# A change to a kernel

A Trainium2 kernel in Tile. Each change is traced through the code before it is run; then its result is given, and at the end why.

## The inputs

From the reference program:

~~~python
D_MODEL = 1024
BATCH = 1
SEQ = 512
DEPTH = 2
N_A_LAYERS = DEPTH // 2
N_B_LAYERS = DEPTH - N_A_LAYERS
SSM_GROUP = 16
SSM_GROUPS = D_MODEL // SSM_GROUP
SSM_STATE = 64
DT_MIN = 1e-3
DT_MAX = 1e-1
HEAD_DIM = 64
N_HEADS = D_MODEL // HEAD_DIM
DILATED_BRANCHES = ((128, 1), (512, 4), (2048, 16))
N_BRANCHES = len(DILATED_BRANCHES)
BRANCH_WIDTH = N_HEADS * HEAD_DIM
Q_WIDTH = N_BRANCHES * BRANCH_WIDTH
D_FF = 4 * D_MODEL
BLOCK = 128
EPS = 1e-6
NEG = -1e30
kernel_name = "yoco_s5_dilated_attn_hybrid"
_drawn_inputs = setup_inputs
def setup_inputs(seed: int = 0) -> dict:
    key = jax.random.key(seed)
    ks = jax.random.split(key, 24)
    f32 = jnp.float32
    def nrm(k, shape, std):
        return jax.random.normal(k, shape, f32) * std
    n_idx = jnp.arange(SSM_STATE, dtype=f32)
    gp = (N_A_LAYERS, SSM_GROUPS, SSM_STATE)
    return {
        "x": nrm(ks[0], (BATCH, SEQ, D_MODEL), 1.0),
        "c": nrm(ks[1], (BATCH, D_MODEL), 1.0),
        "ln_g": 1.0 + nrm(ks[2], (DEPTH, 2, D_MODEL), 0.02),
        "ada_w": nrm(ks[3], (DEPTH, 2, D_MODEL, 3 * D_MODEL), 0.5 * D_MODEL ** -0.5),
        "ada_b": nrm(ks[4], (DEPTH, 2, 3 * D_MODEL), 0.02),
        "ssm_lam_re": -0.5 + nrm(ks[5], gp, 0.01),
        "ssm_lam_im": math.pi * n_idx + nrm(ks[6], gp, 0.01),
        "ssm_log_dt": jax.random.uniform(ks[7], (N_A_LAYERS, SSM_GROUPS), f32, math.log(DT_MIN), math.log(DT_MAX)),
        "ssm_b_re": nrm(ks[8], gp + (SSM_GROUP,), (2 * SSM_GROUP) ** -0.5),
        "ssm_b_im": nrm(ks[9], gp + (SSM_GROUP,), (2 * SSM_GROUP) ** -0.5),
        "ssm_c_re": nrm(ks[10], (N_A_LAYERS, SSM_GROUPS, SSM_GROUP, SSM_STATE), 0.5),
        "ssm_c_im": nrm(ks[11], (N_A_LAYERS, SSM_GROUPS, SSM_GROUP, SSM_STATE), 0.5),
        "ssm_d": nrm(ks[12], (N_A_LAYERS, D_MODEL), 1.0),
        "ssm_w_glu": nrm(ks[13], (N_A_LAYERS, D_MODEL, 2 * D_MODEL), D_MODEL ** -0.5),
        "kv_g": 1.0 + nrm(ks[14], (D_MODEL,), 0.02),
        "kv_ada_w": nrm(ks[15], (D_MODEL, 2 * D_MODEL), 0.5 * D_MODEL ** -0.5),
        "kv_ada_b": nrm(ks[16], (2 * D_MODEL,), 0.02),
        "w_kv": nrm(ks[17], (D_MODEL, 2 * Q_WIDTH), D_MODEL ** -0.5),
        "attn_w_q": nrm(ks[18], (N_B_LAYERS, D_MODEL, Q_WIDTH), D_MODEL ** -0.5),
        "attn_w_o": nrm(ks[19], (N_B_LAYERS, BRANCH_WIDTH, D_MODEL), BRANCH_WIDTH ** -0.5),
        "mlp_w1": nrm(ks[20], (DEPTH, D_MODEL, D_FF), D_MODEL ** -0.5),
        "mlp_w2": nrm(ks[21], (DEPTH, D_FF, D_MODEL), D_FF ** -0.5),
        "final_g": 1.0 + nrm(ks[22], (D_MODEL,), 0.02),
    }
def setup_inputs(seed=0):
    import zlib
    import numpy as np
    out = dict(_drawn_inputs(seed))
    spreads = {}
    factors = {'ln_g': 4.254, 'ssm_lam_re': 8.0, 'kv_g': 8.0, 'kv_ada_b': 8.0, 'final_g': 2.835}
    for name, (base, spread) in spreads.items():
        noise = np.random.default_rng([zlib.crc32(name.encode()), seed]).standard_normal(out[name].shape)
        drawn = base * np.exp(spread * noise) if base else spread * noise
        out[name] = __import__('jax').numpy.asarray(drawn.astype(out[name].dtype))
    for name, factor in factors.items():
        out[name] = (out[name] * factor).astype(out[name].dtype)
    return out
~~~

## The kernel

This version passes the check below. Parts that the changes do not touch are left out, as marked.

~~~python
import math
from contextlib import ExitStack, contextmanager
import concourse.bass as bass
import concourse.tile as tile
from concourse import mybir
from concourse._compat import with_exitstack
F32 = mybir.dt.float32
F32R = mybir.dt.float32r
AF = mybir.ActivationFunctionType
ALU = mybir.AluOpType
P = 128
D = 1024
KT = D // P
T = 512
FF = 4 * D
L = 8
NC = T // L
GI = 32
EPS = 1e-6
MAGIC = 1.5 * 2.0 ** 23
TWO_PI_1 = 6.28125
TWO_PI_2 = 0.0019350051879882812
TWO_PI_3 = 2.0 * math.pi - TWO_PI_1 - TWO_PI_2
NEG = -1e30
C_ID = 0
C_ONE = 128
C_SWAP = 256
C_DK = 384
C_SG = 416
C_REP = 418
C_MSK = 546
C_BLK = 562
C_MOD = 566
C_N = 598
HALF = [slice(0, T // 2), slice(T // 2, T)]
M_W = [64 * (qb + 1) + (256 if qb else 128) for qb in range(4)]
# ... lines 37 to 69 left out
class Trunk:
    def __init__(self, ctx, tc, a, out):
        self.tc, self.nc, self.a, self.out = tc, tc.nc, a, out
        self.dbg = {}
        self.sb = ctx.enter_context(tc.tile_pool(name="sb", bufs=1))
        self.ps = ctx.enter_context(tc.tile_pool(name="ps", bufs=1, space=bass.MemoryType.PSUM))
        self.dram = ctx.enter_context(tc.tile_pool(name="dr", bufs=1, space=bass.MemoryType.DRAM))
        self.n = 0
    def t(self, shape, tag, bufs=1, dt=F32):
        self.n += 1
        return self.sb.tile(shape, dt, name=f"{tag}_{self.n}", tag=tag, bufs=bufs)
    def w(self, shape, dt=F32):
        return self.t(shape, "W", 13, dt)
    def hid(self, shape, dt=F32):
        return self.t(shape, "hid", 4, dt)
    def mm_ps(self):
        self.n += 1
        return self.ps.tile([P, 512], F32, name=f"mm{self.n}", tag="mm", bufs=4)
    def aux_ps(self):
        self.n += 1
        return self.ps.tile([P, 512], F32, name=f"aux{self.n}", tag="aux", bufs=4)
    def setup(self):
        nc, a = self.nc, self.a
        self.cst = self.t([P, C_N], "cst")
        nc.sync.dma_start(self.cst, a["cst"])
        self.ident = self.cst[:, C_ID:C_ID + P]
        self.ones = self.cst[:, C_ONE:C_ONE + P]
        self.swap = self.cst[:, C_SWAP:C_SWAP + P]
        self.eps = self.t([P, 1], "eps")
        nc.vector.memset(self.eps, EPS)
        crow = self.t([KT, P], "vnat0")
        nc.sync.dma_start(crow, a["c"][0].rearrange("(k p) -> k p", p=P))
        pt = self.aux_ps()
        nc.tensor.transpose(pt[:, 0:KT], crow, self.ident[0:KT, 0:KT])
        ex = self.t([P, KT], "cex")
        nc.scalar.activation(ex, pt[:, 0:KT], AF.Exp, scale=-1.0)
        nc.vector.tensor_scalar(ex, ex, 1.0, None, ALU.add)
        nc.vector.reciprocal(ex, ex)
        self.cs = self.t([P, KT], "cs")
        nc.vector.tensor_tensor(self.cs, pt[:, 0:KT], ex, ALU.mult)
        self.cb = self.t([P, KT, 32], "aacc")
        nc.gpsimd.tensor_copy(self.cb, self.cs.unsqueeze(2).broadcast_to([P, KT, 32]))
# ... lines 112 to 127 left out
    def vectors(self):
        nc = self.nc
        self.vec = {}
        for gi, (grp, n, nat) in enumerate(self.vec_rows):
            pt = self.aux_ps()
            nc.tensor.transpose(pt[:, 0:n], nat, self.ident[0:n, 0:n])
            col = self.t([P, n], f"vcol{gi}")
            nc.scalar.copy(col, pt[:, 0:n])
            o = 0
            for name, _, m in grp:
                self.vec[name] = col[:, o:o + m]
                o += m
    def load_x(self):
        nc, a = self.nc, self.a
        xn = [self.hid([P, 4, 512]) for _ in range(2)]
        xv = a["x"][0].rearrange("(c i l) (s f) -> i s c l f", i=2, l=4, s=2)
        for i in range(2):
            for s in range(2):
                nc.sync.dma_start(xn[i][s * 64:(s + 1) * 64], xv[i, s])
        self.x_nat = xn
        self.h = [self.t([P, T], f"h{k}") for k in range(KT)]
    def norm_x(self):
        nc = self.nc
        xn = self.x_nat
        ss = self.t([P, L], "ss")
        junk = self.t([P, 512], "sqs")
        for l in range(L):
            nc.scalar.activation(junk, xn[l // 4][:, l % 4], AF.Square, accum_out=ss[:, l:l + 1])
        pt = self.aux_ps()
        nc.tensor.matmul(pt[:, 0:L], self.swap, ss, start=True, stop=True)
        self.rs = self.t([P, L], "rs")
        nc.scalar.activation(self.rs, pt[:, 0:L], AF.Sqrt, bias=self.eps, scale=1.0 / D)
        self.xg = [self.w([P, 16, L, 16]) for _ in range(2)]
    def scale_x(self, hf):
        for l in range(L):
            self.nc.scalar.activation(self.xg[hf][:, :, l], self.x_nat[l // 4][:, l % 4, hf * 256:(hf + 1) * 256]
                                      .rearrange("p (g c) -> p g c", c=16), AF.Identity, scale=self.rs[:, l:l + 1])
    def transpose_x(self, fts):
        nc = self.nc
        for ft in fts:
            for hb in range(2):
                pt = self.mm_ps().rearrange("p (r s c) -> p r s c", r=4, s=2)
                for r in range(4):
                    nc.tensor.transpose(pt[:, r], self.x_nat[hb][:, r, ft * P:(ft + 1) * P], self.ident)
                for s in range(2):
                    hv = self.h[ft + 4 * s].rearrange("p (c l) -> p l c", l=L)
                    nc.scalar.copy(hv[:, hb * 4:hb * 4 + 4], pt[:, :, s, :])
    def skip(self):
        nc = self.nc
        pt = self.aux_ps()
        nc.tensor.transpose(pt[0:32, 0:64], self.dn.rearrange("g e c -> g (e c)"), self.ident[0:64, 0:64])
        self.dT = self.t([32, 64], "dT")
        nc.scalar.copy(self.dT, pt[0:32, 0:64])
# ... lines 181 to 193 left out
    def ada_load(self, fts):
# ... lines 195 to 208 left out
        return tiles
    def ada_dot(self, pa, tiles, ks):
        nc = self.nc
        n = tiles[0].shape[-1]
        for k in ks:
            for j in range(4):
                nc.tensor.matmul(pa[j * 32:(j + 1) * 32, 0:n], self.cb[:, k], tiles[k][:, j // 2, j % 2],
                                 start=(k == 0), stop=(k == KT - 1), tile_position=(0, j * 32))
    def ada_first(self, fts, pa):
        nc = self.nc
        nf = len(fts)
# ... lines 220 to 238 left out
        for i, ft in enumerate(fts):
            self.mod[ft] = m[:, :, i]
        def finish():
            nc.vector.tensor_copy(m.rearrange("p i f s g -> p (i f s g)"), pm[:, 0:ng * 6])
            nc.vector.scalar_tensor_tensor(m[:, 1], m[:, 1], 1.0, m[:, 2], ALU.add, ALU.mult)
        return finish
    def ssm_in_tr(self, ft):
        nc = self.nc
        self.unit[ft] = self.unit[ft] or {}
        self.unit[ft]["ups"] = []
        xg = self.xg[ft // 2]
        for hb in range(2):
            pt = self.mm_ps().rearrange("p (g x) -> p g x", g=4)
            for j in range(4):
                g = ft % 2 * 8 + hb * 4 + j
                nc.tensor.transpose(pt[:, j], xg[:, g].rearrange("p l c -> p (l c)"), self.ident)
            self.unit[ft]["ups"].append(pt)
    def ssm_in(self, ft):
        nc = self.nc
        u = self.unit[ft]
        ut = u["uu"][:, 0]
        for hb, pt in enumerate(u["ups"]):
            sh, g = [self.mod[ft][:, i, :, hb * 4:hb * 4 + 4].rearrange("p s g -> p g s")
                     .unsqueeze(3).broadcast_to([P, 4, 2, NC]) for i in range(2)]
            uv = ut[:, hb * 4:hb * 4 + 4].rearrange("p g (s c) -> p g s c", s=2)
            nc.vector.tensor_tensor(uv, pt.rearrange("p g (s c) -> p g s c", s=2), g, ALU.mult)
            nc.vector.tensor_tensor(uv, uv, sh, ALU.add)
    def cmul(self, eng, outr, outi, ar, ai, br, bi, t1, t2):
        eng.tensor_tensor(outr, ar, br, ALU.mult)
        eng.tensor_tensor(t1, ai, bi, ALU.mult)
        eng.tensor_tensor(outi, ar, bi, ALU.mult)
        eng.tensor_tensor(t2, ai, br, ALU.mult)
        eng.tensor_tensor(outr, outr, t1, ALU.subtract)
        eng.tensor_tensor(outi, outi, t2, ALU.add)
    def pinned(self, *only):
        @contextmanager
        def cm():
            start = self.here()
            yield
            self.pin(start, *only)
        return cm()
    def here(self):
        return len(self.nc.cur_bb.bb.instructions)
    def pin(self, start, *only):
        nc = self.nc
        last = {}
        engines = [e.engine for e in only or (nc.tensor, nc.scalar, nc.vector, nc.gpsimd)]
        for i in nc.cur_bb.bb.instructions[start:]:
            if i.engine not in engines:
                continue
            if i.engine in last:
                self.after(i, last[i.engine])
            last[i.engine] = i
    def ssm_params(self):
        nc, a = self.nc, self.a
        v = nc.vector
        G = 64
# ... lines 296 to 324 left out
        def two(y):
            return y.unsqueeze(1).broadcast_to([G, 2, G])
# ... lines 327 to 332 left out
        for cst in (TWO_PI_1, TWO_PI_2, TWO_PI_3):
# ... lines 334 to 379 left out
    def ssm_powers(self):
# ... lines 381 to 383 left out
        G = 64
# ... lines 385 to 426 left out
        def grow(n, o, m):
            br = er[:, :, n:n + 1].broadcast_to([P, GI, m])
            bi = ei[:, :, n:n + 1].broadcast_to([P, GI, m])
            a, b = slice(o, o + m), slice(n + o, n + o + m)
            self.cmul(v, er[:, :, b], ei[:, :, b], er[:, :, a], ei[:, :, a], br, bi, ew[:, 0, :, 0:m], ew[:, 1, :, 0:m])
# ... lines 432 to 437 left out
    def pw4(self, i, ft, s, n):
        g = s * GI + ft * 8
        return self.pw[i][:, 0:n, g:g + 8].rearrange("p l g -> p g l").unsqueeze(3).broadcast_to([P, 8, n, 16])
    def ch4(self, x, i, ft, s, n):
        g = s * GI + ft * 8
        return x[:, i, g:g + 8].unsqueeze(2).broadcast_to([P, 8, n, 16])
    def ssm_p_tiles(self, ft):
        u = self.unit[ft] = self.unit[ft] or {}
        u["pp"] = self.w([P, 16, 8, 16])
        u["pT"] = self.w([P, 16, P])
        u["zs"] = self.w([P, 4, 8, NC])
        u["uu"] = (self.w if ft < 2 else self.hid)([P, 2, 8, P])
    def ssm_p(self, ft, s, eng):
        u = self.unit[ft]
        pp = u["pp"][:, s * 8:s * 8 + 8]
        tp = u["zs"][:, 2 * s:2 * s + 2].rearrange("p i g c -> p (i g c)").rearrange("p (g l c) -> p g l c", g=8, c=16)
        eng.tensor_tensor(pp, self.pw4(2, ft, s, 8), self.ch4(self.bT, 0, ft, s, 8), ALU.mult)
        eng.tensor_tensor(tp, self.pw4(3, ft, s, 8), self.ch4(self.bT, 1, ft, s, 8), ALU.mult)
        eng.tensor_tensor(pp, pp, tp, ALU.add)
    def ssm_p_tr(self, ft, s):
        nc = self.nc
        u = self.unit[ft]
        for hb in (2 * s, 2 * s + 1):
            pt = self.aux_ps().rearrange("p (g x) -> p g x", g=4)
            for j in range(4):
                nc.tensor.transpose(pt[:, j], u["pp"][:, hb * 4 + j].rearrange("p l c -> p (l c)"), self.ident)
            nc.scalar.copy(u["pT"][:, hb * 4:hb * 4 + 4], pt)
# ... lines 465 to 510 left out
    def ssm_k_copy(self, ft):
        nc = self.nc
        u = self.unit[ft]
        pk = u["pk"]
        mt = u["mt"] = self.mt[ft % 2]
        for a_ in range(4):
            z0 = 2 * a_ * 16
            ar = slice(a_ * 32, (a_ + 1) * 32)
            for q_ in range(4):
                nc.scalar.copy(mt[ar, q_, :, z0:], pk[q_ * 32:(q_ + 1) * 32, :, 0:P - z0])
# ... lines 521 to 535 left out
    def ssm_scan(self, ft, eng):
# ... lines 537 to 555 left out
        S = u["S"] = u["zs"][:, 0:2].rearrange("p i g c -> p (i g c)").rearrange("p (g s c) -> p g s c", s=2, c=NC)
# ... lines 557 to 586 left out
    def ssm_out_tr(self, ft):
# ... lines 588 to 598 left out
        for s in range(2):
            nc.scalar.copy(uz[:, 2 * s], z[s])
            self.z[ft + 4 * s] = (uz[:, 2 * s], uz[:, 2 * s + 1])
        def finish():
            for s in range(2):
                nc.vector.tensor_tensor(uz[:, 2 * s + 1], z[s], uz[:, 2 * s].bitcast(F32), ALU.subtract)
        return finish
    def next_weights(self, depth=3):
        while self.stream and len(self.ready) <= depth:
            self.ready.append(self.weights(self.stream.pop(0)))
        return self.ready.pop(0)
    def weight_stream(self):
        a = self.a
        w = a["ssm_w_glu"][0]
        s = [[w[:, ob * P:(ob + 1) * P], w[:, D + ob * P:D + (ob + 1) * P]] for ob in range(KT)]
        for layer in range(2):
            w1, w2 = a["mlp_w1"][layer], a["mlp_w2"][layer]
            for q in range(4):
                s += [[w1[:, q * D + c * 256:q * D + c * 256 + 256]] for c in range(4)]
                s += [[w2[q * D:(q + 1) * D, c * 256:c * 256 + 256]] for c in range(4)]
            if layer == 0:
                wk, wq, wo = a["w_kv"], a["attn_w_q"][0], a["attn_w_o"][0]
                for pair in range(KT):
                    if pair % 2 == 0:
                        s += [[wk[:, 3 * D + b * D + pair * P:3 * D + b * D + pair * P + 256]] for b in range(3)]
                    s += [[w_[:, b * D + pair * P:b * D + pair * P + P] for w_ in (wk, wq)] for b in range(3)]
                s += [[wo[:, c * 256:c * 256 + 256]] for c in range(4)]
        return s
    def weights(self, aps):
# ... lines 628 to 634 left out
        wh = self.w([P, KT, 256], F32R)
        wl = self.w([P, KT, 256], F32R)
        for i in range(2):
            ks = slice(i * 4, i * 4 + 4)
            nc.scalar.copy(wh[:, ks], raw[:, ks])
            nc.vector.tensor_tensor(wl[:, ks], raw[:, ks], wh[:, ks].bitcast(F32), ALU.subtract)
        return wh, wl
    def linear(self, w, u, outs, order=range(KT)):
        for i, o in enumerate(outs):
            for _ in self.linear_steps([x[:, :, i * P:(i + 1) * P] for x in w], u, o, order):
                pass
    def linear_steps(self, w, u, o, order=range(KT), stop=True, start=True):
        nc = self.nc
        wh, wl = w
        for k in order:
            uh, ul = u[k]
            nc.tensor.matmul(o, wh[:, k], uh, start=(start and k == order[0]), stop=False)
            nc.tensor.matmul(o, wh[:, k], ul, start=False, stop=False)
            nc.tensor.matmul(o, wl[:, k], uh, start=False, stop=(stop and k == order[-1]))
            yield
    def side(self, n):
        ends, self.ends = self.ends, []
        for _ in range(min(n, len(self.jobs))):
            self.ends.append(self.jobs.pop(0)())
        if not self.jobs:
            ends, self.ends = ends + self.ends, []
        for end in ends:
            end()
    def after(self, i, j):
        self.tc.add_manual_dep(
            i, j.name, mybir.DependencyInfo(mybir.DependencyClass.NoSync, mybir.DependencyReason.DATA), reason="order")
    def h_add(self, k, src, gate, stats, cs=slice(0, T)):
        nc = self.nc
        self.mark = nc.vector.scalar_tensor_tensor(self.h[k][:, cs], src[:, cs], gate[:, k:k + 1], self.h[k][:, cs],
                                                   ALU.mult, ALU.add).ins
        if stats:
            self.square(k, cs)
    def square(self, k, cs):
        nc = self.nc
        if k == KT - 1:
            self.sq_last = self.t([P, T // 2], "aacc")
            nc.scalar.activation(self.sq_last, self.h[k][:, cs], AF.Square)
            return
        if k == 0:
            self.sq = self.t([P, T], "sqs")
        t = self.t([P, T], "sg", 2) if k else self.sq
        nc.scalar.activation(t[:, cs], self.h[k][:, cs], AF.Square)
        if k:
            nc.vector.tensor_tensor(self.sq[:, cs], self.sq[:, cs], t[:, cs], ALU.add)
    def last_pair(self, wts, u, post):
        ps = [self.mm_ps(), self.mm_ps()]
        self.pin_start = self.here()
        for half in range(2):
            cs = HALF[half]
            uc = [(x[:, cs], y[:, cs]) for x, y in u]
            for j in range(2):
                for k, _ in enumerate(self.linear_steps(wts[j], uc, ps[j][:, cs])):
                    if half and j and k in (0, 4):
                        self.pump()
                post(j, ps, cs)
            self.pending += self.rstd(half)
    def pair(self, wt):
        return [[x[:, :, j * P:(j + 1) * P] for x in wt] for j in range(2)]
    def pump(self):
        if self.pending:
            self.pending.pop(0)()
    def pumped(self):
        while self.pending:
            self.pump()
        self.pin(self.pin_start, self.nc.tensor)
    def glu(self, gate):
        nc = self.nc
        u = [self.z[k] for k in range(KT)]
        def post(ob, ps, sg, cs=slice(0, T)):
            nc.vector.tensor_tensor(sg[:, cs], ps[:, cs], sg[:, cs], ALU.mult)
            self.h_add(ob, sg, gate, True, cs)
        def sigmoid(pg, tag="sg"):
            sg = self.t([P, T], tag, 2)
            nc.scalar.activation(sg, pg, AF.Sigmoid)
            return sg
        for ob in range(KT - 2):
            wt = self.next_weights(1 if ob < 2 else 3)
            ps = [self.mm_ps(), self.mm_ps()]
            self.linear(wt, u, ps, (0, 4, 1, 5, 2, 6, 3, 7))
            post(ob, ps[0], sigmoid(ps[1]))
            self.side(2)
        wt = [self.next_weights(), self.next_weights()]
        sg = []
        for w in wt:
            pg = self.mm_ps()
            self.linear([x[:, :, P:] for x in w], u, [pg])
            sg.append(sigmoid(pg, "rstd"))
        self.last_pair([[x[:, :, 0:P] for x in w] for w in wt], u,
                       lambda j, ps, cs: post(KT - 2 + j, ps[j], sg[j], cs))
    def rstd(self, half):
        nc = self.nc
        pa = self.aux_ps()
        sq = (self.sq[:, HALF[half]], self.sq_last)
        r = self.rcol[half] = self.t([P, 2], "rcol", 2)
        self.r[half] = pa[:, 0:256]
        def columns():
            for tb in range(2):
                for i, x in enumerate(sq):
                    nc.tensor.matmul(pa[:, 256 + tb:257 + tb], x[:, tb * P:(tb + 1) * P], self.ones[:, 0:1],
                                     start=(i == 0), stop=(i == 1))
            nc.scalar.activation(r, pa[:, 256:258], AF.Sqrt, bias=self.eps, scale=1.0 / D)
            nc.vector.reciprocal(r, r)
        def spread():
            for tb in range(2):
                nc.tensor.matmul(pa[:, tb * P:(tb + 1) * P], r[:, tb:tb + 1].broadcast_to([P, P]), self.ident,
                                 start=True, stop=True)
        return [columns] if self.columns_only else [columns, spread]
    def gain(self, g, scale, tag):
        o = self.t([P, KT], tag)
        self.nc.vector.scalar_tensor_tensor(o, scale, 1.0, g, ALU.add, ALU.mult)
        return o
    def u_parts(self, tiles):
        return [(tiles[k % 4][:, k // 4 * 2], tiles[k % 4][:, k // 4 * 2 + 1]) for k in range(KT)]
    def modulate(self, g, shift, u, half, share=False):
        nc = self.nc
        cs = HALF[half]
        for k in range(KT):
            if k % 2 == 0:
                t2 = self.t([P, 2, T // 2], "rstd" if k % 4 else "sg", 2)
            t = t2[:, k % 2]
            uh, ul = [x[:, cs] for x in u[k]]
            nc.vector.scalar_tensor_tensor(t, self.h[k][:, cs], g[:, k:k + 1], self.r[half], ALU.mult, ALU.mult)
            if share and k % 2:
                nc.scalar.activation(t, t, AF.Identity, bias=shift[:, k:k + 1])
                nc.scalar.copy(uh, t)
                nc.gpsimd.tensor_tensor(ul, t, uh.bitcast(F32), ALU.subtract)
                continue
            nc.scalar.activation(uh, t, AF.Identity, bias=shift[:, k:k + 1])
            nc.vector.scalar_tensor_tensor(ul, t, shift[:, k:k + 1], uh.bitcast(F32), ALU.add, ALU.subtract)
    def uz_tiles(self):
        return [self.t([P, 4, T], f"uz{k}", dt=F32R) for k in range(4)]
    def hid_tiles(self):
        return [self.hid([P, 4, T], F32R) for _ in range(4)]
    def mlp(self, layer, ada, gate):
        nc = self.nc
        lng = self.vec["ln_g"][:, (layer * 2 + 1) * 8:(layer * 2 + 2) * 8]
        g = self.gain(lng, ada[:, 8:16], f"gm{layer}")
        u = self.u_parts(self.hid_tiles())
        for q in range(4):
            hu = self.u_parts(self.uz_tiles())
            def act(f, ps):
                rl = self.t([P, T], "sg", 2)
                nc.scalar.activation(rl, ps, AF.Relu)
                nc.scalar.activation(hu[f][0], rl, AF.Square)
                nc.vector.tensor_tensor(rl, rl, rl, ALU.mult)
                nc.vector.tensor_tensor(hu[f][1], rl, hu[f][0].bitcast(F32), ALU.subtract)
            if q == 0:
                wt = [self.next_weights(), self.next_weights()]
                ps = [self.mm_ps(), self.mm_ps(), self.aux_ps(), self.aux_ps()]
                for half in range(2):
                    cs = HALF[half]
                    self.modulate(g, ada[:, 0:8], u, half)
                    uc = [(x[:, cs], y[:, cs]) for x, y in u]
                    steps = [self.linear_steps([x[:, :, i % 2 * P:i % 2 * P + P] for x in wt[i // 2]], uc, ps[i][:, cs])
                             for i in range(4)]
                    for k in range(KT):
                        for st in steps:
                            next(st)
                        if k:
                            self.pump()
                    if half == 0:
                        self.pumped()
                for i in range(4):
                    act(i, ps[i])
                self.side(3)
            for c in range(2 if q == 0 else 0, 4):
                wt = self.next_weights()
                ps = [self.mm_ps(), self.mm_ps()]
                self.linear(wt, u, ps)
                for j in range(2):
                    act(c * 2 + j, ps[j])
                self.side(1)
            for c in range(4):
                wt = self.next_weights()
                if q == 3 and c == 3:
                    self.last_pair(self.pair(wt), hu, lambda j, ps, cs: self.h_add(6 + j, ps[j], gate, True, cs))
                    continue
                ps = [self.mm_ps(), self.mm_ps()]
                self.linear(wt, hu, ps)
                for j in range(2):
                    self.h_add(c * 2 + j, ps[j], gate, q == 3)
                self.side(2 if c < 2 and q < 3 else 1)
    def masks(self):
        nc = self.nc
        self.msk = self.t([P, sum(M_W)], "bz", dt=mybir.dt.bfloat16)
        m = self.w([P, sum(M_W)])
        nc.sync.dma_start(m, self.a["msk"])
        nc.gpsimd.tensor_copy(self.msk, m)
    def attn_scores(self, pair, u, kq):
# ... lines 829 to 831 left out
        W = M_W[qb]
# ... lines 833 to 835 left out
        nc.tensor.matmul(ps[:, 2 * n:2 * n + P], q1[rows, qb * P:(qb + 1) * P], k1[rows, qb * P:(qb + 1) * P],
                         start=True, stop=True)
        if qb:
            nc.tensor.matmul(ps[:, 2 * n + P:2 * n + 2 * P], q1[rows, qb * P:(qb + 1) * P],
                             k1[rows, (qb - 1) * P:qb * P], start=True, stop=True)
        for b in (1, 2):
            kb, q_b = kq[b]
            kv_ = kb.rearrange("p (j r) -> p r j", r=4)
            qv = q_b.rearrange("p (j r) -> p r j", r=4)
            for r in range(4):
                nc.tensor.matmul(ps[r * 32:(r + 1) * 32, (b - 1) * n:b * n], qv[rows, r, qb * 32:(qb + 1) * 32],
                                 kv_[rows, r, 0:n], start=True, stop=True, tile_position=(e * 64, r * 32))
        o = sum(M_W[:qb])
        st = self.t([P, 4], "st", 4)
        nc.vector.tensor_tensor_reduce(ps[:, 0:W], ps[:, 0:W], self.msk[:, o:o + W], 1.0, -3e38,
                                       ALU.add, ALU.max, st[:, 0:1])
        nc.vector.tensor_scalar(st[:, 1:2], st[:, 0:1], -0.125, None, ALU.mult)
        p = self.t([P, T], "sg", 2)
        nc.scalar.activation(p[:, 0:W], ps[:, 0:W], AF.Exp, bias=st[:, 1:2], scale=0.125, accum_out=st[:, 2:3])
        nc.vector.reciprocal(st[:, 3:4], st[:, 2:3])
        return p, st
    def attn_turn(self, u, p, pt):
# ... lines 858 to 873 left out
    def attn_out(self, pair, u, pt, st, v, po, on):
# ... lines 875 to 879 left out
        oc = po[:, u * 64:u * 64 + 64]
        nc.tensor.matmul(oc, pt[:, 2], v[0][:, qb, vc], start=True, stop=False)
        if qb:
            nc.tensor.matmul(oc, pt[:, 3], v[0][:, qb - 1, vc], start=False, stop=False)
        for b in (1, 2):
            for r in range(4):
                rows = slice(r * 32, r * 32 + 32)
                nc.tensor.matmul(oc[rows], pt[0:n, b - 1, rows], v[b][0:n, r, vc],
                                 start=False, stop=(b == 2), tile_position=(0, r * 32))
        nc.vector.tensor_scalar(on[:, e * 64:e * 64 + 64], oc, st[:, 3:4], None, ALU.mult)
    def attention(self, adaq, adakv, gate):
        nc, a = self.nc, self.a
        gk = self.gain(self.vec["kv_g"], adakv[:, 8:16], "gk")
        gq = self.gain(self.vec["ln_g"][:, 16:24], adaq[:, 8:16], "gq")
        ukv, uq = self.u_parts(self.hid_tiles()), self.u_parts(self.uz_tiles())
        self.modulate(gk, adakv[:, 0:8], ukv, 0, True)
        hs = self.dram.tile([KT, P, T], F32, name="h_spill")
        for k in range(KT):
            nc.sync.dma_start(hs[k], self.h[k])
        ow = [None] * KT
        kqs, vs, oparts = [None] * KT, [None] * 4, []
        def proj_v(quad):
            vs[quad] = []
            for b in range(3):
                wt = self.next_weights(2)
                n = quad * 3 + b
                if n % 2 == 0:
                    self.v2 = self.w([P, 2, 4, 256])
                vt = self.v2[:, n % 2]
                for half in range(2):
                    ps = self.mm_ps().rearrange("p (t n) -> p t n", t=2)
                    first = n == 0
                    order = [(j, k) for j in range(2) for k in range(KT)]
                    if first:
                        order = [(j, k) for k in range(KT) for j in range(2)]
                    if first and half:
                        self.modulate(gk, adakv[:, 0:8], ukv, 1, True)
                    for j, k in order:
                        if first and not half and j == 0 and k in (3, 5):
                            self.pump()
                        tb = half * 2 + j
                        us = []
                        for x in ukv[k]:
                            us.append(x[:, tb * P:(tb + 1) * P] if b == 0 else
                                      x.rearrange("p (j r) -> p r j", r=4)[:, tb])
                        wh, wl = wt[0][:, k], wt[1][:, k]
                        nc.tensor.matmul(ps[:, j], us[0], wh, start=(k == 0 and not (first and j)), stop=False)
                        nc.tensor.matmul(ps[:, j], us[0], wl, start=False, stop=False)
                        nc.tensor.matmul(ps[:, j], us[1], wh, start=False,
                                         stop=(k == KT - 1 and not (first and j == 0)))
                        yield 0.327
                    nc.scalar.copy(vt[:, half * 2:half * 2 + 2], ps)
                    if first and half:
                        for i in range(2):
                            self.modulate(gq, adaq[:, 0:8], uq, i)
                vs[quad].append(vt)
        def proj_kq(pair):
            ta = self.w([P, 4, T])
            tb_ = self.w([P, 4, T])
            kq = [(ta[:, 0], ta[:, 1]), (ta[:, 2], ta[:, 3]), (tb_[:, 0], tb_[:, 1])]
            for b in range(3):
                wt = self.next_weights(2)
                for i, u in enumerate((ukv, uq)):
                    ps = self.mm_ps()
                    for _ in self.linear_steps((wt[0][:, :, i * P:i * P + P], wt[1][:, :, i * P:i * P + P]), u, ps):
                        yield 0.64
                    if i == 0:
                        nc.scalar.copy(kq[b][0], ps)
                    elif b == 0:
                        nc.vector.tensor_copy(kq[b][1].rearrange("p (b r i) -> p b i r", b=4, r=4),
                                              ps.rearrange("p (b i r) -> p b i r", b=4, r=4))
                    else:
                        nc.vector.tensor_copy(kq[b][1], ps)
            kqs[pair] = (kq, [tb_[:, 2], tb_[:, 3]])
        uo = []
        def split_o(k):
            if not uo:
                self.uo_tiles = self.uz_tiles()
            oh, ol = [self.uo_tiles[k % 4][:, k // 4 * 2 + i] for i in range(2)]
            nc.scalar.copy(oh, ow[k])
            nc.vector.tensor_tensor(ol, ow[k], oh.bitcast(F32), ALU.subtract)
            uo.append((oh, ol))
        def out_part():
            while ow[KT - 2] is None:
                yield None
            for k in range(KT - 1):
                split_o(k)
            for c in range(2):
                wt = self.next_weights(2)
                for j in range(2 - c):
                    ps = self.mm_ps()
                    w = (wt[0][:, :, j * P:j * P + P], wt[1][:, :, j * P:j * P + P])
                    for _ in self.linear_steps(w, uo, ps, range(KT - 1), False):
                        yield 0.64
                    oparts.append((w, ps))
                if c == 1:
                    oparts.append(((wt[0][:, :, P:], wt[1][:, :, P:]), None))
        def feed():
            for pair in range(KT):
                if pair % 2 == 0:
                    yield from proj_v(pair // 2)
                yield from proj_kq(pair)
            yield from out_part()
        steps = feed()
        state = [0.0]
        def fill(t):
            state[0] += t
            while state[0] > 0:
                c = next(steps, None)
                if c is None:
                    state[0] = 0.0
                    return
                state[0] -= c
        KQ, V = 6 * 8 * 0.64, 12 * 8 * 0.327
# ... lines 994 to 1019 left out
                        def turn_back(qb=u // 2, on=on, po=po, pair=pair):
                            nc.tensor.transpose(po[:, qb * P:(qb + 1) * P], on, self.ident)
                            if qb == 3:
                                o = ow[pair] = self.t([P, T], f"h{pair}")
                                nc.vector.tensor_copy(o.rearrange("p (b i r) -> p b r i", b=4, r=4),
                                                      po.rearrange("p (b r i) -> p b r i", b=4, r=4))
# ... lines 1026 to 1045 left out
    def final(self):
# ... lines 1047 to 1053 left out
        for half in range(2):
            cs = HALF[half]
            for k in range(KT):
                nc.scalar.activation(f[k][:, cs], self.h[k][:, cs], AF.Identity, scale=g[:, k:k + 1])
            for tb in range(2):
                ts = slice((half * 2 + tb) * P, (half * 2 + tb + 1) * P)
                o = self.w([P, D])
                for hf in range(2):
                    pt = self.aux_ps()
                    if hf:
                        self.pump()
                    for k in range(4):
                        nc.tensor.transpose(pt[:, k * P:(k + 1) * P], f[hf * 4 + k][:, ts], self.ident)
                    ov = o[:, hf * 512:(hf + 1) * 512]
                    r = self.rcol[half][:, tb:tb + 1]
                    if hf:
                        nc.scalar.activation(ov, pt, AF.Identity, scale=r)
                    else:
                        nc.vector.tensor_scalar(ov, pt, r, None, ALU.mult)
                nc.sync.dma_start(self.out[0, ts], o)
    def ada_jobs(self, w, ncols, b, tag, shared=()):
        nc = self.nc
        nk = ncols // P
        o = self.t([P, nk], tag)
        part = self.t([P, nk * 4], "apart", 2)
        def job(c0):
            raw = self.w([P, KT, 256])
            nc.sync.dma_start(raw, w[:, c0:c0 + 256].rearrange("(k p) n -> p k n", p=P))
            if c0 // 256 % 4 in shared:
                for k in range(KT):
                    nc.scalar.activation(raw[:, k], raw[:, k], AF.Identity, scale=self.cs[:, k:k + 1])
                for n in (4, 2, 1):
                    nc.gpsimd.tensor_tensor(raw[:, 0:n], raw[:, 0:n], raw[:, n:2 * n], ALU.add)
                acc, tr = raw[:, 0], raw[:, 1]
            else:
                acc, tr = self.t([P, 256], "aacc"), raw[:, 0]
                nc.vector.tensor_scalar(acc, raw[:, 0], self.cs[:, 0:1], None, ALU.mult)
                for k in range(1, KT):
                    nc.vector.scalar_tensor_tensor(acc, raw[:, k], self.cs[:, k:k + 1], acc, ALU.mult, ALU.add)
            def tail():
                i = nc.vector.transpose(tr, acc)
                if tr is not raw[:, 0] and self.mark is not None:
                    self.after(i.ins, self.mark)
                nc.vector.tensor_reduce(part[:, c0 // 32:c0 // 32 + 8], tr.rearrange("p (n i) -> p n i", i=32),
                                        mybir.AxisListType.X, ALU.add)
                if c0 + 256 == ncols:
                    finish()
            return tail
        def finish():
            pa = self.aux_ps()
            pv = part.rearrange("p (k c) -> p c k", c=4)
            for c in range(4):
                nc.tensor.matmul(pa[c * 32:(c + 1) * 32, 0:nk], self.cst[:, C_MOD:C_MOD + 32], pv[:, c],
                                 start=True, stop=True, tile_position=(0, c * 32))
            nc.vector.tensor_tensor(o, pa[:, 0:nk], b, ALU.add)
        for c0 in range(0, ncols, 256):
            self.jobs.append(lambda c0=c0: job(c0))
        return o
    def ssm(self, pool, dve):
        self.mod = [None] * 4
        self.vectors_load()
        w0 = self.ada_load([0])
        w1 = self.ada_load([1, 2, 3])
        d0, d1 = self.aux_ps(), self.aux_ps()
        powers = self.ssm_powers()
        next(powers)
        self.ada_dot(d0, w0, range(KT))
        next(powers)
        self.norm_x()
        self.vectors()
        self.skip()
        self.spread_vectors()
        self.nc.vector.reciprocal(self.rs, self.rs)
        mod_end = self.ada_first([0], d0)
        self.scale_x(0)
        self.transpose_x([0, 1])
        self.ada_dot(d1, w1, range(0, 3))
        for _ in powers:
# ... lines 1132 to 1140 left out
        for n in range(4):
# ... lines 1142 to 1153 left out
            if n:
                end = self.ssm_out_tr(n - 1)
            self.ssm_k(n)
            if n < 3:
# ... lines 1158 to 1164 left out
            else:
                end()
            if n < 3:
                self.ssm_p_tr(n + 1, 1)
            self.ssm_k_copy(n)
            if n == 0:
                self.scale_x(1)
        self.ssm_out(3)
        self.ssm_out_tr(3)()
    def run(self):
        nc, a = self.nc, self.a
        stop = getattr(self, "stop", None)
        self.jobs, self.ends, self.mark, self.pending = [], [], None, []
        self.r, self.rcol, self.columns_only = [None] * 2, [None] * 2, False
        self.stream, self.ready = self.weight_stream(), []
        self.setup()
        self.z = [None] * KT
        self.unit = [None] * 4
        pool, dve = nc.gpsimd, nc.vector
        self.ssm_params()
        with self.pinned():
            self.ssm(pool, dve)
        ab = self.vec["ada_b"]
        def ada(n, gate):
            c0, c1 = (2, 3) if gate else (0, 2)
            return self.ada_jobs(a["ada_w"][n // 2, n % 2][:, c0 * D:c1 * D], (c1 - c0) * D,
                                 ab[:, n * 24 + c0 * 8:n * 24 + c1 * 8], f"ada{n}{c0}")
        gates = [ada(0, True)]
        self.side(4)
        ada1 = ada(1, False)
        self.glu(gates[0])
        if stop == "h1":
            return
        self.side(len(self.jobs))
        gates.append(ada(1, True))
        adakv = self.ada_jobs(a["kv_ada_w"], 2 * D, self.vec["kv_b"], "adakv")
        ada2 = ada(2, False)
        gates.append(ada(2, True))
        ada3 = ada(3, False)
        gates.append(ada(3, True))
        self.mlp(0, ada1, gates[1])
        if stop == "h2":
            return
        self.side(len(self.jobs))
        self.masks()
        self.attention(ada2, adakv, gates[2])
        if stop == "h3":
            return
        self.columns_only = True
        self.mlp(1, ada3, gates[3])
        if stop == "h4":
            return
        self.final()
@with_exitstack
def trunk_kernel(ctx, tc, a, out):
    Trunk(ctx, tc, a, out).run()
_INS = ["x", "c", "ln_g", "ada_w", "ada_b", "ssm_lam_re", "ssm_lam_im", "ssm_log_dt", "ssm_b_re", "ssm_b_im",
        "ssm_c_re", "ssm_c_im", "ssm_d", "ssm_w_glu", "kv_g", "kv_ada_w", "kv_ada_b", "w_kv",
        "attn_w_q", "attn_w_o", "mlp_w1", "mlp_w2", "final_g"]
def kernel(**inputs):
# ... lines 1225 to 1228 left out
    from concourse.bass_utils import run_bass_kernel_spmd as _run
    nc = _bacc.Bacc("TRN2", target_bir_lowering=False, num_devices=1)
    arrays, args = {}, {}
    given = {name: inputs[name] for name in _INS}
    given.update(_constants())
    for name, value in given.items():
        v = _np.ascontiguousarray(value)
        arrays[f"in_{name}_dram"] = v
        args[name] = nc.dram_tensor(f"in_{name}_dram", v.shape, _mybir.dt.from_np(v.dtype),
                                    kind="ExternalInput").ap()
    out = nc.dram_tensor("out_0_dram", (1, T, D), F32, kind="ExternalOutput").ap()
    with _tile.TileContext(nc, schedule_with_timeline_sim=True) as tc:
        trunk_kernel(tc, args, out)
    r = _run(nc, [arrays], core_ids=[0])
    return r.results[0]["out_0_dram"]
~~~

## The check

Each version is built for the chip and then run in the instruction-level simulator with its race detector on. The run must end, and the outputs must be finite and agree with the reference within bounds. A version can fail by a data race, a semaphore race, a deadlock, NaN or inf, wrong values, a read of memory that it has not written, or a refusal by the build. The simulator fills memory that was never written with NaN and refuses most reads of bytes that still belong to an earlier tile. Tile gives a tile its slot at its first write; tiles of one tag take their slots in the order in which the code first writes them, while other ready work may be reordered; a deadlock over slots is found when the kernel is built. The race detector takes semaphore waits and drains, with what follows from them, as order. Queue order serves between TensorE's matmuls and transposes, except in the row-tile case below; on another engine it does not order a compute instruction's write after an earlier compute instruction's read, whatever the distance. It also counts as data races, when nothing orders them, two engines on one PSUM bank and 32-partition quadrant, reads included; two matmuls from different row tiles of one tiling mode into one bank and quadrant; and two Pool instructions in which different Q7 cores both read or both write the same 16 partitions, the cores being counted from each operand's start partition. A wait on an engine's compute instruction covers its earlier compute instructions. Most reads of SBUF or PSUM bytes last written under another tensor's name are refused, padding included.

## Change 1, to the kernel above

~~~diff
--- before.py
+++ after.py
@@ -650,16 +650,17 @@
             uh, ul = u[k]
             nc.tensor.matmul(o, wh[:, k], uh, start=(start and k == order[0]), stop=False)
             nc.tensor.matmul(o, wh[:, k], ul, start=False, stop=False)
-            nc.tensor.matmul(o, wl[:, k], uh, start=False, stop=(stop and k == order[-1]))
+            self.pe_mark = nc.tensor.matmul(o, wl[:, k], uh, start=False, stop=(stop and k == order[-1])).ins
             yield
     def side(self, n):
         ends, self.ends = self.ends, []
+        for end in ends:
+            end()
         for _ in range(min(n, len(self.jobs))):
             self.ends.append(self.jobs.pop(0)())
-        if not self.jobs:
-            ends, self.ends = ends + self.ends, []
-        for end in ends:
-            end()
+    def side_rest(self):
+        while self.jobs or self.ends:
+            self.side(1)
     def after(self, i, j):
         self.tc.add_manual_dep(
             i, j.name, mybir.DependencyInfo(mybir.DependencyClass.NoSync, mybir.DependencyReason.DATA), reason="order")
@@ -738,7 +739,7 @@
                     nc.tensor.matmul(pa[:, 256 + tb:257 + tb], x[:, tb * P:(tb + 1) * P], self.ones[:, 0:1],
                                      start=(i == 0), stop=(i == 1))
             nc.scalar.activation(r, pa[:, 256:258], AF.Sqrt, bias=self.eps, scale=1.0 / D)
-            nc.vector.reciprocal(r, r)
+            self.dve_pump = nc.vector.reciprocal(r, r).ins
         def spread():
             for tb in range(2):
                 nc.tensor.matmul(pa[:, tb * P:(tb + 1) * P], r[:, tb:tb + 1].broadcast_to([P, P]), self.ident,
@@ -754,11 +755,15 @@
         nc = self.nc
         cs = HALF[half]
         for k in range(KT):
+            if k:
+                yield
             if k % 2 == 0:
                 t2 = self.t([P, 2, T // 2], "rstd" if k % 4 else "sg", 2)
             t = t2[:, k % 2]
             uh, ul = [x[:, cs] for x in u[k]]
-            nc.vector.scalar_tensor_tensor(t, self.h[k][:, cs], g[:, k:k + 1], self.r[half], ALU.mult, ALU.mult)
+            i = nc.vector.scalar_tensor_tensor(t, self.h[k][:, cs], g[:, k:k + 1], self.r[half], ALU.mult, ALU.mult)
+            if half == 0 and k == 4:
+                self.after(i.ins, self.dve_pump)
             if share and k % 2:
                 nc.scalar.activation(t, t, AF.Identity, bias=shift[:, k:k + 1])
                 nc.scalar.copy(uh, t)
@@ -766,6 +771,9 @@
                 continue
             nc.scalar.activation(uh, t, AF.Identity, bias=shift[:, k:k + 1])
             nc.vector.scalar_tensor_tensor(ul, t, shift[:, k:k + 1], uh.bitcast(F32), ALU.add, ALU.subtract)
+    def some(self, steps, n=99):
+        for _ in range(n):
+            next(steps, None)
     def uz_tiles(self):
         return [self.t([P, 4, T], f"uz{k}", dt=F32R) for k in range(4)]
     def hid_tiles(self):
@@ -788,7 +796,8 @@
                 ps = [self.mm_ps(), self.mm_ps(), self.aux_ps(), self.aux_ps()]
                 for half in range(2):
                     cs = HALF[half]
-                    self.modulate(g, ada[:, 0:8], u, half)
+                    mod = self.modulate(g, ada[:, 0:8], u, half)
+                    self.some(mod, 4)
                     uc = [(x[:, cs], y[:, cs]) for x, y in u]
                     steps = [self.linear_steps([x[:, :, i % 2 * P:i % 2 * P + P] for x in wt[i // 2]], uc, ps[i][:, cs])
                              for i in range(4)]
@@ -797,6 +806,8 @@
                             next(st)
                         if k:
                             self.pump()
+                        if k >= 2:
+                            self.some(mod, 1)
                     if half == 0:
                         self.pumped()
                 for i in range(4):
@@ -892,7 +903,8 @@
         gk = self.gain(self.vec["kv_g"], adakv[:, 8:16], "gk")
         gq = self.gain(self.vec["ln_g"][:, 16:24], adaq[:, 8:16], "gq")
         ukv, uq = self.u_parts(self.hid_tiles()), self.u_parts(self.uz_tiles())
-        self.modulate(gk, adakv[:, 0:8], ukv, 0, True)
+        mod = self.modulate(gk, adakv[:, 0:8], ukv, 0, True)
+        self.some(mod, 4)
         hs = self.dram.tile([KT, P, T], F32, name="h_spill")
         for k in range(KT):
             nc.sync.dma_start(hs[k], self.h[k])
@@ -913,10 +925,13 @@
                     if first:
                         order = [(j, k) for k in range(KT) for j in range(2)]
                     if first and half:
-                        self.modulate(gk, adakv[:, 0:8], ukv, 1, True)
+                        self.some(self.modulate(gk, adakv[:, 0:8], ukv, 1, True))
                     for j, k in order:
-                        if first and not half and j == 0 and k in (3, 5):
-                            self.pump()
+                        if first and not half and j == 0:
+                            if k in (2, 4):
+                                self.pump()
+                            if k > 2:
+                                self.some(mod, 1)
                         tb = half * 2 + j
                         us = []
                         for x in ukv[k]:
@@ -931,7 +946,7 @@
                     nc.scalar.copy(vt[:, half * 2:half * 2 + 2], ps)
                     if first and half:
                         for i in range(2):
-                            self.modulate(gq, adaq[:, 0:8], uq, i)
+                            self.some(self.modulate(gq, adaq[:, 0:8], uq, i))
                 vs[quad].append(vt)
         def proj_kq(pair):
             ta = self.w([P, 4, T])
@@ -1097,14 +1112,16 @@
                 nc.vector.tensor_reduce(part[:, c0 // 32:c0 // 32 + 8], tr.rearrange("p (n i) -> p n i", i=32),
                                         mybir.AxisListType.X, ALU.add)
                 if c0 + 256 == ncols:
-                    finish()
+                    self.ends.append(finish)
             return tail
         def finish():
             pa = self.aux_ps()
             pv = part.rearrange("p (k c) -> p c k", c=4)
             for c in range(4):
-                nc.tensor.matmul(pa[c * 32:(c + 1) * 32, 0:nk], self.cst[:, C_MOD:C_MOD + 32], pv[:, c],
-                                 start=True, stop=True, tile_position=(0, c * 32))
+                i = nc.tensor.matmul(pa[c * 32:(c + 1) * 32, 0:nk], self.cst[:, C_MOD:C_MOD + 32], pv[:, c],
+                                     start=True, stop=True, tile_position=(0, c * 32))
+                if c == 0 and self.pe_mark is not None:
+                    self.after(i.ins, self.pe_mark)
             nc.vector.tensor_tensor(o, pa[:, 0:nk], b, ALU.add)
         for c0 in range(0, ncols, 256):
             self.jobs.append(lambda c0=c0: job(c0))
@@ -1174,7 +1191,7 @@
     def run(self):
         nc, a = self.nc, self.a
         stop = getattr(self, "stop", None)
-        self.jobs, self.ends, self.mark, self.pending = [], [], None, []
+        self.jobs, self.ends, self.mark, self.pe_mark, self.pending = [], [], None, None, []
         self.r, self.rcol, self.columns_only = [None] * 2, [None] * 2, False
         self.stream, self.ready = self.weight_stream(), []
         self.setup()
@@ -1190,12 +1207,12 @@
             return self.ada_jobs(a["ada_w"][n // 2, n % 2][:, c0 * D:c1 * D], (c1 - c0) * D,
                                  ab[:, n * 24 + c0 * 8:n * 24 + c1 * 8], f"ada{n}{c0}")
         gates = [ada(0, True)]
-        self.side(4)
+        self.side_rest()
         ada1 = ada(1, False)
         self.glu(gates[0])
         if stop == "h1":
             return
-        self.side(len(self.jobs))
+        self.side_rest()
         gates.append(ada(1, True))
         adakv = self.ada_jobs(a["kv_ada_w"], 2 * D, self.vec["kv_b"], "adakv")
         ada2 = ada(2, False)
@@ -1205,7 +1222,7 @@
         self.mlp(0, ada1, gates[1])
         if stop == "h2":
             return
-        self.side(len(self.jobs))
+        self.side_rest()
         self.masks()
         self.attention(ada2, adakv, gates[2])
         if stop == "h3":
~~~

### Trace

1. The hunks in order.
   - `linear_steps`: stores the last `wl` matmul of each k as `self.pe_mark`.
   - `side`: pending ends now run before the new jobs, and the "no jobs left, run every end" branch is gone. `side_rest` loops `side(1)` until both lists are empty.
   - `rstd`: `self.dve_pump` names the reciprocal on `rcol`.
   - `modulate`: becomes a generator that yields before each k of 1..7, with an order edge at half 0, k = 4. `some` advances it.
   - `mlp` q = 0: 4 steps of `mod` first, then one step per k >= 2.
   - `attention`: the same for half 0 of `ukv`, but with one step per k > 2. The pumps move to k = 2, 4, and the other `modulate` calls are drained by `some`.
   - `ada_jobs`: the last tail now appends `finish` to `self.ends`. The first matmul of `finish` gets an edge from `pe_mark`.
   - `run`: `pe_mark` starts as None, and `side_rest` replaces three `side` calls.

2. `pe_mark` and the edge in `finish`. `run` sets None before the first `finish`, and `finish` tests `self.pe_mark is not None`. The edge runs from an already traced TensorE instruction to a later one, the same direction as the `pin` chains. No cycle arises from it.

3. Is `dve_pump` set before `modulate` uses it? `last_pair` queues columns and spread of half 0, pumps both during half 1 (k = 0 and 4 of j = 1), then queues those of half 1. The use sits at half 0, k = 4. By then `columns` has run at least once, so the attribute exists, and it names an earlier VectorE instruction.

4. `mlp` q = 0, the generator counts.
   - `some(mod, 4)` finishes k = 0..3.
   - At loop k = 2 the pump and `some` produce u[4], at k = 3 u[5], at k = 4 u[6], at k = 5 u[7]. Extra calls return None.
   - The matmuls of k = 4 come after u[4], and those of k = 7 after u[7].
   - For half 1, `self.r[1]` comes from `spread`. Columns run at k = 1 of half 0, spread at k = 2, and `pumped` empties the rest. Half 1's first reads of `r[1]` follow.

5. `attention`, first projection.
   - `mod` has done k = 0..3. With `first`, the order is k outer.
   - j = 0: k = 2 pumps columns; k = 3 produces u[4]; k = 4 pumps spread and produces u[5]; k = 5 and 6 give u[6] and u[7].
   - Each u[k] is traced before its matmul. The half 1 modulate follows the spread, as k = 4 precedes half 1.
   - The h tiles are only read by the spill and by `mod`. The code that drives `fill` is left out in part, but the first rewrite of h visible in print is in `turn_back`, which waits on attention outputs.

6. `side` before `glu`. `ada(0, True)` queues four jobs (1024 / 256).
   - `side_rest` calls: job 0; tail 0 and job 1; tail 1 and job 2; tail 2 and job 3; tail 3, which appends `finish` to the new `self.ends`; then `finish`.
   - The assignment `ends, self.ends = self.ends, []` comes before the loop, so the append lands in the fresh list and is not lost.
   - gates[0] is written before `glu`.

7. `glu`. `ada1` has 8 jobs and six `side(2)` calls are made. Calls 1 to 4 issue the jobs, call 5 runs the last tails, call 6 runs `finish`. The `side_rest` after `glu` would drain anything left. `ada1` is written before `mlp(0, ada1, ...)` reads it.

8. `mlp(0)` with gates[1]. The preceding `side_rest` leaves both lists empty, then `gates.append(ada(1, True))` queues four jobs first, followed by 32 others. By hand at q = 0:
   - `self.side(3)`: no ends; jobs 0, 1, 2 issued; ends = tails 0 to 2.
   - c = 2, `self.side(1)`: tails 0 to 2; job 3; ends = [tail 3].
   - c = 3, `self.side(1)`: tail 3 runs and, with `c0 + 256 == ncols` at c0 = 768, does `self.ends.append(finish)`; then job 4, the first of `adakv`; ends = [finish, tail 4].
   - Second loop, c = 0: `self.linear(wt, hu, ps)`, then `self.h_add(c * 2 + j, ps[j], gate, q == 3)` for j = 0, 1.
   - Only then `self.side(2 if c < 2 and q < 3 else 1)`, whose ends include `finish`.

9. Question: does anything write `gate` before that `h_add`? `gate` is `o = self.t([P, nk], tag)`, with tag `ada12` and nk = 8. The only printed write is `nc.vector.tensor_tensor(o, pa[:, 0:nk], b, ALU.add)` inside `finish`. `h_add` reads `gate[:, k:k + 1]` for k = 0 and 1, as the pointer scalar of `scalar_tensor_tensor`.
   - Before the change, the third `side` call ran job 4 and then tail 3, and that tail called `finish()` directly, so the write preceded `h_add` in the code.
   - Now the write follows two reads in program order. Tile derives dependencies from access history, so a read before any write gets no producer edge, and the later write becomes a write-after-read behind it.
   - The tag `ada12` belongs to this one tile, with bufs = 1, so no earlier tile of that tag supplies data either. The two `h_add` instructions read 4 bytes per partition that were never written. No scheduling freedom repairs this, because the dependency is recorded the wrong way round.

10. The remaining vectors. `adakv`, `ada2`, gates[2], `ada3` and gates[3] are first read in `attention` or `mlp(1)`, after the `side_rest` that follows `mlp(0)`. That loop empties jobs and ends, `finish` included. Those stay in order.

11. Space and engine legality: no new tile or tag is added, and every operand kind existed already. PSUM use by `finish` is the same one aux bank.

12. Weighing. The early read of gates[1] at q = 0, c = 0 of the first MLP is certain on every schedule, since it is fixed by the order in which the code is traced. Its direct form is a read of a tile before its first write. The tile would have no written bytes, so a refusal as unwritten memory is the expected first report. NaN spreading into h[0] and h[1], or a refusal at build for a tile without a slot, are less likely forms of the same fault. No other hunk shows a fault in the printed lines. The forecast is a failure by reading memory never written.

Verdict before the run: it reads memory that it has not written, or goes out of bounds (chance of passing: 3 in 100).

### Result

The version read memory that it had not written, or went out of bounds.

~~~text
RuntimeError: Attempt to read data for sbuf tensor ada12_303_2356 (id: 213) accessed memory that's uninitialized
~~~

## Trying a fix

Step 9 found this fault: the message's `ada12_303_2356` is gates[1], tag `ada12`, read by `h_add` before `finish` writes it. A repair must run the pending `finish` earlier; `self.side(0)` after the first down-projection `linear` does so, keeping the deferral and issuing no job.

~~~diff
--- before.py
+++ after.py
@@ -828,4 +828,6 @@
                 ps = [self.mm_ps(), self.mm_ps()]
                 self.linear(wt, hu, ps)
+                if q == 0 and c == 0:
+                    self.side(0)
                 for j in range(2):
                     self.h_add(c * 2 + j, ps[j], gate, q == 3)
~~~

At that point ends holds `finish` and tail 4; both are traced before the two `h_add` calls, so the gate has its producer. Job counts and raw tiles stay the same, and `finish` takes one aux bank after the four q = 0 accumulators were read. In `mlp(1)` the lists are empty. The remaining risk is a scheduling deadlock from tail 4 moving ahead, or a fault in the attention hunks that the early stop hid; both look small. Chance of passing: 88 in 100.

The patched version passed the check.

The pass confirms that `self.side(0)` before `h_add` cures the order; the patched version was not run on a chip. It gives up part of the deferral at one place: `finish` and tail 4 are now traced ahead of the first two `h_add` calls, whose gate still comes from `finish`. By the same count, issuing the fourth gate job one `side` call earlier would also trace `finish` before `h_add`. The attention hunks passed only together with the rest.

## Why change 1 failed

The deciding rule is that a dependency follows trace order: a read traced before the tile's only write gets no producer. It comes from the way dependencies are recorded, from the accesses already traced. The message names the tensor, not the instruction; by the printed code the reader is the first `h_add` of `mlp(0)`.

Before the change, the tail that `side` ran called `finish()` itself, ahead of `h_add`. A chip would be harmed too: by the code, the MLP update added to `h[0]` and `h[1]` at q = 0 would be scaled by whatever bytes lay there.

The trace in hindsight. The forecast before the run was right. Step 9 decided it, on the call-by-call count of step 8. Recounting gives the same numbers: 4 gate jobs, 32 others, and 8 `ada1` jobs over six `side(2)` calls. The result settles step 12's doubt about form: the build let the kernel through and the simulator refused the read. The order of the `modulate` generators in steps 4 and 5 is supported by the patched version passing with them unchanged. Step 5 leaned partly on the left-out driver of `fill`, and said so. Its list of the readers of the h tiles was too short: the `modulate` calls for half 1 of `ukv` and for both halves of `uq` read them too. These are reads as well, so its finding that the first printed rewrite of h is in `turn_back` stands.

To carry over. When a queued callback is changed to queue its last part instead of calling it, recount by hand, for every consumer, how many queue calls are traced before its first read, starting with the consumer that has the fewest.
